# A change to a kernel

A Trainium2 kernel in raw Bass. Each change is traced through the code before it is run; then its result is given, and at the end why.

## The inputs

From the reference program:

~~~python
D_MODEL = 1024
BATCH = 1
SEQ = 512
DEPTH = 1
NSA_HEADS = 8
NSA_GROUPS = 2
HEADS_PER_GROUP = NSA_HEADS // NSA_GROUPS
HEAD_DIM = 64
NSA_WIDTH = NSA_HEADS * HEAD_DIM
KV_WIDTH = NSA_GROUPS * HEAD_DIM
CMP_BLOCK = 32
CMP_STRIDE = 16
CMP_HIDDEN = 256
SEL_BLOCK = 64
SEL_TOPK = 16
WINDOW = 512
Q_BLOCK = 64
ROPE_THETA = 10000.0
FORCED_SCORE = 1.0e4
NEG = -1.0e30
S5_WIDTH = D_MODEL // 2
S5_GROUP = 16
S5_GROUPS = S5_WIDTH // S5_GROUP
S5_STATE = 64
DT_MIN = 1.0e-3
DT_MAX = 1.0e-1
N_BRANCHES = 2
RMS_EPS = 1.0e-6
D_IN = NSA_WIDTH + 6 * KV_WIDTH + 3 * NSA_HEADS + NSA_WIDTH + 2 * S5_WIDTH + N_BRANCHES * D_MODEL
kernel_name = "hybrid_nsa_s5_gated_block"
~~~

The reference program's inputs, by name, type and shape:

~~~text
x: float32 [1, 512, 1024]
norm_g: float32 [1, 1024]
w_in: float32 [1, 1024, 4888]
cmp_pos_k: float32 [1, 32, 64]
cmp_pos_v: float32 [1, 32, 64]
cmp_w1_k: float32 [1, 2048, 256]
cmp_w2_k: float32 [1, 256, 64]
cmp_w1_v: float32 [1, 2048, 256]
cmp_w2_v: float32 [1, 256, 64]
s5_lam_re: float32 [1, 32, 64]
s5_lam_im: float32 [1, 32, 64]
s5_log_dt: float32 [1, 32]
s5_b_re: float32 [1, 32, 64, 16]
s5_b_im: float32 [1, 32, 64, 16]
s5_c_re: float32 [1, 32, 16, 64]
s5_c_im: float32 [1, 32, 16, 64]
s5_d: float32 [1, 512]
w_glu: float32 [1, 512, 512]
b_glu: float32 [1, 512]
w_proj_nsa: float32 [1, 512, 1024]
w_proj_s5: float32 [1, 512, 1024]
w_out: float32 [1, 1024, 1024]
final_g: float32 [1024]
~~~

## The kernel

This version passes the check below. Parts that the changes do not touch are left out, as marked.

~~~python
from contextlib import ExitStack
import concourse.bass as bass
from concourse import mybir
F32 = mybir.dt.float32
F32R = mybir.dt.float32r
ALU = mybir.AluOpType
ACT = mybir.ActivationFunctionType
AX_X = mybir.AxisListType.X
P = 128
T, D = 512, 1024
NT = T // P
KT = D // P
HEADS, GROUPS, DH = 8, 2, 64
HPG = HEADS // GROUPS
NC = 32
S5W = 512
SG, SC, SN = 32, 16, 64
CH = 4
NCH = T // CH
RUN, NRUN = 8, NCH // 8
RUN2 = 4
GP = SG // 2
EPS = 1.0e-6
BIG = 1.0e30
TWO_PI = 6.283185307179586
MAGIC = 12582912.0
PI_A, PI_B = 6.28125, 0.0019340515136718750
PI_C = TWO_PI - PI_A - PI_B
COL = dict(q=0, kc=512, vc=640, ksl=768, vsl=896, kwi=1024, vwi=1152, gl=1280, gn=1304, u=1816, gs=2328,
           mga=2840, mgb=3864)
VAL_N = 2 * P + 3 * HEADS
NRAW, NSPLIT = 3, 2
BLK = 1024
def weight_blocks():
    b = [(f"u{t}", 1) for t in range(4)] + [(f"q{t}", 1) for t in range(4)]
    b += [(n, 1) for n in ("ksl", "kwi", "kc", "vc", "val0", "val1", "val2")]
    b += [(f"w1k{i}", 0) for i in range(4)] + [(f"w1v{i}", 0) for i in range(4)]
    b += [(n, 1) for n in ("gs0", "gs1", "gs2", "gs3", "gn0", "gn1", "glu0", "gn2", "glu1", "gn3")]
    for dp in range(4):
        b += [(f"pb{dp}", 1), (f"mgb{2 * dp}", 1), (f"mgb{2 * dp + 1}", 1)]
        b += [(f"pa{dp}", 1), (f"mga{2 * dp}", 1), (f"mga{2 * dp + 1}", 1)]
    b += [(f"wo{q}_{h}", 1) for q in range(4) for h in range(2)]
    return b
F_LOW_AFTER = ["gn2", "glu1", "gn3", "pb0"]
O_LOW_AFTER = ["gn2", "gn3", "mgb0", "mgb1"]
def two_tiles(step, steps):
    k = steps.index(step)
    return 2 * k, 2 * k + 1
TILE_SETS = ((3,), (0, 1), (2,))
def attention_steps():
    return [(r, b, tiles) for r in range(HPG) for b in range(2) for tiles in TILE_SETS]
def width(tiles):
    return sum(P * (i + 1) for i in tiles)
def tile_offsets(tiles):
    return [(i, width(tiles[:k])) for k, i in enumerate(tiles)]
VAL_KT = [(0, 3), (3, 6), (6, 8)]
FILL = dict(gn0=(0, 3), gn1=(5, 8), glu0=(10, 11), glu1=(12, 13), gn2=(15, 18), glu2=(19, 20), glu3=(21, 22), gn3=(24, 26))
def fill_pieces():
    at = {}
    for job, (s0, s1) in FILL.items():
        n = 4 if job[:3] == "glu" else KT
        cuts = [n * k // (s1 - s0 + 1) for k in range(s1 - s0 + 2)]
        for k in range(s1 - s0 + 1):
            at[s0 + k] = (job, cuts[k], cuts[k + 1])
    return at
D_TERM_AT, GELU_AT, Z_SPLIT_AT = (4, 5), (5, 6), (6, 7)
LAG = 3
def bank_plan():
    uses, reads, jobs = [0] * 8, [0] * 8, {}
    def use(job, bank, nreads=1, nfills=1):
        before = reads[bank]
        uses[bank] += nfills
        reads[bank] += nreads
        jobs[job] = (bank, before, uses[bank], reads[bank])
    ring = [0]
    def pj(job, nreads=1, banks=tuple(range(8))):
        use(job, banks[ring[0] % len(banks)], nreads)
        ring[0] += 1
    for kt in range(KT):
# ... lines 80 to 115 left out
    NS = len(steps)
# ... lines 117 to 126 left out
        for job in FILL:
# ... lines 128 to 131 left out
        for kind in ("B", "MB", "A", "MA"):
            for d in (2 * dp, 2 * dp + 1):
                pj(f"{kind}{d}")
    for q in range(4):
        for m in range(2):
            pj(f"W{q}_{m}")
    return jobs
def build_program(nc, a, out):
    blocks = weight_blocks()
    block_at = {n: k for k, (n, _) in enumerate(blocks)}
# ... lines 142 to 148 left out
    NS = len(steps)
    pieces = fill_pieces()
    rows_before = [2 * sum(len(t) for _, _, t in steps[:s]) for s in range(NS + 1)]
    J = bank_plan()
    ctx = ExitStack()
    with ctx:
        def sb(name, shape, dt=F32):
            return ctx.enter_context(nc.sbuf_tensor(name, shape, dt))
        def shared(name, size, *sets):
            made = {}
            for tensors in sets:
                with ExitStack() as once:
                    for n, shape, dt in tensors:
                        made[n] = once.enter_context(nc.sbuf_tensor(n, shape, dt))
            sb(name, [P, size])
            return made
        hT_hi = sb("hT_hi", [P, KT, T], F32R)
        hT_lo = sb("hT_lo", [P, KT, T], F32R)
        raw = sb("raw", [P, NRAW, BLK])
        w_hi = sb("w_hi", [P, NSPLIT, BLK], F32R)
        w_lo = sb("w_lo", [P, NSPLIT, BLK], F32R)
# ... lines 170 to 173 left out
        x_sb, u_perm, probT, r_sb = (m[n] for n in ("x_sb", "u_perm", "probT", "r_sb"))
        qr = sb("qr", [P, HPG, T])
# ... lines 176 to 179 left out
        bb, kr, gfin = m["bb"], m["kr"], m["gfin"]
# ... lines 181 to 191 left out
        W, pb_sb, U_sh, Y_sb, oT_hi, oT_lo = (
            m[n] for n in ("W", "pb_sb", "U_sh", "Y_sb", "oT_hi", "oT_lo"))
# ... lines 194 to 198 left out
        b_rows, E, WT, prob, m_hi = m["b_rows"], (m["E_re"], m["E_nim"]), m["WT"], m["prob"], m["m_hi"]
# ... lines 200 to 203 left out
        X, z_hi, z_lo, m_lo = m["X"], m["z_hi"], m["z_lo"], m["m_lo"]
# ... lines 205 to 210 left out
        TT, yT, f_hi, f_lo = (m[n] for n in ("TT", "yT", "f_hi", "f_lo"))
# ... lines 212 to 222 left out
        CT = sb("CT", [P, 2, GP, SC])
# ... lines 224 to 242 left out
        rms = sb("rms", [P, 6, NT])
        ssq4 = sb("ssq4", [P, NT, 4])
        bank = [ctx.enter_context(nc.psum_tensor(f"bank{i}", [P, 512], F32)) for i in range(8)]
# ... lines 246 to 250 left out
        def power_table(tile, n):
            first, count = table_at[n]
            return tile[:, first:first + 2 * count * GP].rearrange("p (r k q) -> p r k q", r=2, k=count)
        pw_sb, pq_sb, ps_sb = (power_table(powers_sb, n) for n in ("pw", "pq", "ps"))
        pw, pq, ps = (power_table(bank[7], n) for n in ("pw", "pq", "ps"))
        def sem(name):
            return ctx.enter_context(nc.semaphore(name))
# ... lines 258 to 263 left out
        hi_done, lo_done, part_used = (sem(n) for n in ("w_hi_done", "w_lo_done", "w_part_used"))
# ... lines 265 to 277 left out
        bias_done, th_done, f_split, oT_split, m_split, r_done, fin_sq, fin_var, fin_sqrt, rg_done, root_done, stored = (sem(n) for n in (
            "half_bias_done", "tanh_done", "f_split", "oT_split", "merged_split", "residual_done", "final_squares", "final_variance",
            "final_sqrt", "times_gain", "final_root", "stored"))
        y_ready = [sem(f"out{i}_ready") for i in range(NT)]
        zhi_done, fhi_done = sem("z_hi_done"), sem("f_hi_done")
        kc_zero = sem("kcT_zeroed")
        ohi_done = sem("oT_hi_done")
        inv_done = sem("inverse_root_done")
        u_scr = nc.dram_tensor("u_scratch", (S5W, CH, NCH), F32, kind="Internal").ap()
        y_scr = nc.dram_tensor("y_scratch", (S5W, CH, NCH), F32, kind="Internal").ap()
        w4 = W[:, :, :, :].rearrange("p (q r) e c -> p r q e c", r=2)
        def bk(job):
            return bank[J[job][0]]
        def open_bank(eng, job):
            b, before, _, _ = J[job]
            if before:
                eng.wait_ge(drained[b], before)
        def fill(ins, job):
            ins.then_inc(filled[J[job][0]], 1)
        def wait_fill(eng, job):
            b, _, fills, _ = J[job]
            eng.wait_ge(filled[b], fills)
        def drain(ins, job):
            ins.then_inc(drained[J[job][0]], 1)
        def wait_drained(eng, job):
            b, _, _, reads = J[job]
            eng.wait_ge(drained[b], reads)
        def last_job(name):
# ... lines 306 to 312 left out
                return f"M{base[2].upper()}{n}"
            if name[:3] == "w1k" or name[:3] == "w1v":
                return f"H{name[2].upper()}" if name[3] == "3" else None
            if name[:2] == "wo":
                return f"W{name[2]}_1" if name[4] == "1" else None
            if base == "val":
                return f"V{NT - 1}" if n == "2" else None
            return name
        part_at = {n: k + 1 for k, n in enumerate(n for n, _ in blocks if last_job(n) is None)}
        def wait_used(eng, name):
            if last_job(name) is None:
                eng.wait_ge(part_used, part_at[name])
            else:
                wait_fill(eng, last_job(name))
        raw_count, count = {}, [0] * NRAW
        for k, (n, _) in enumerate(blocks):
            count[k % NRAW] += 32 if n[:3] == "val" or n[:2] in ("gn", "pa") else 16
            raw_count[n] = count[k % NRAW]
        def slot(name):
            return split_at[name] % NSPLIT
        def block_source(name):
            w_in = a["w_in"][0]
            if name[:3] == "w1k" or name[:3] == "w1v":
                w, i = a["cmp_w1_" + name[2]][0], int(name[3])
                return w.rearrange("(kt p) n -> p kt n", p=P)[:, 4 * i:4 * i + 4, :], (4, 256)
            if name[:3] == "glu":
                i = int(name[3])
                return a["w_glu"][0].rearrange("(kt p) n -> p kt n", p=P)[:, :, 256 * i:256 * i + 256], (4, 256)
            if name[:2] in ("pa", "pb"):
                w, i = a["w_proj_nsa" if name[1] == "a" else "w_proj_s5"][0], int(name[2])
                return w.rearrange("(kt p) n -> p kt n", p=P)[:, :, 256 * i:256 * i + 256], (4, 256)
            if name[:2] == "wo":
                q, h = int(name[2]), int(name[4])
                w = a["w_out"][0].rearrange("(kt p) n -> p kt n", p=P)
                return w[:, 4 * h:4 * h + 4, 256 * q:256 * q + 256], (4, 256)
            w = w_in.rearrange("(kt p) n -> p kt n", p=P)
            base = name.rstrip("0123456789")
            n = int(name[len(base):] or 0)
            if base == "val":
                k0, k1 = VAL_KT[n]
                return w[:, k0:k1, :], (k1 - k0, VAL_N)
            return w[:, :, COL[base] + P * n:COL[base] + P * n + P], (KT, P)
        def view(buf, s, dims):
            return buf[:, s, 0:dims[0] * dims[1]].rearrange("p (k n) -> p k n", n=dims[1])
        def wdims(name):
            return block_source(name)[1]
        ctx.enter_context(nc.allow_non_contiguous_dma(reason="small parameter vectors, one element per partition"))
        block = ctx.enter_context(nc.Block())
        @block.sync
        def _(sp):
            for i in range(NT):
                sp.dma_start(x_sb[:, i, :], a["x"][0, P * i:P * i + P, :]).then_inc(x_in[i], 16)
            def u_to_scratch():
                for t in range(4):
                    wait_drained(sp, f"u{t}")
                    sp.dma_start(u_scr[P * t:P * t + P], u_perm[:, t]).then_inc(u_out, 16)
            def u_from_scratch():
                sp.wait_ge(u_out, 64)
                for m in range(4):
                    wait_drained(sp, f"WT{m}")
                wait_drained(sp, "KR")
                by_pos = u_scr.rearrange("(q r c) s k -> r s c q k", r=2, c=SC)
                for par in range(2):
                    for e in range(CH):
                        row = SN * par + SC * e
                        sp.dma_start(U_sh[row:row + SC], by_pos[par, CH - 1 - e]).then_inc(u_in, 16)
            def y_through_scratch():
                for m in range(8):
                    wait_drained(sp, f"Y{m}")
                by_pos = y_scr.rearrange("(q r c) s k -> r s c q k", r=2, c=SC)
                for par in range(2):
                    for j in range(CH):
                        row = SN * par + SC * j
                        sp.dma_start(by_pos[par, j], Y_sb[row:row + SC]).then_inc(y_out, 16)
                sp.wait_ge(y_out, 16 * 2 * CH)
                sp.dma_start(yT[:, :, :], y_scr.rearrange("(t p) s k -> p t (s k)", p=P)).then_inc(y_in, 16)
            def load(dst, src, s):
                sp.dma_start(dst, src).then_inc(s, 16)
            def parameter_rows():
                sp.dma_start(dt_in[0:GP, :], a["s5_log_dt"][0].rearrange("(q r) -> q r", r=2)).then_inc(dt_row_in, 16)
                for r, n in enumerate(("s5_lam_re", "s5_lam_im")):
                    sp.dma_start(par_rows[0:GP, r, :], a[n][0].rearrange("(q r) p -> q (r p)", r=2)).then_inc(rows_in, 16)
                for r, n in enumerate(("cmp_pos_k", "cmp_pos_v")):
                    sp.dma_start(par_rows[0:GP, 3 + r, :], a[n][0].rearrange("(k j) d -> k (j d)", j=2)).then_inc(rows_in, 16)
                for r, n in enumerate(("s5_d", "b_glu")):
                    sp.dma_start(par_rows[0:4, 5 + r, :], a[n][0].rearrange("(t p) -> t p", p=P)).then_inc(rows_in, 16)
                for r, n in enumerate(("s5_b_re", "s5_b_im")):
                    sp.dma_start(b_rows[0:GP, r], a[n][0].rearrange("(q r) p c -> q (r p) c", r=2)).then_inc(b_in, 16)
            def small_loads():
                for r, n in enumerate(("s5_c_re", "s5_c_im")):
                    load(c_nat[:, r], a[n][0].rearrange("g c p -> (g c) p").rearrange("(t q) p -> q t p", q=P), c_in)
                load(shift[:, :, :], a["shift"], consts_in)
                load(rope[:, :, :], a["rope"], consts_in)
                load(causal[:, :], a["causal"], consts_in)
                load(cmask[:, :, :, :], a["cmask"], consts_in)
                for r, n in enumerate("kv"):
                    load(w2[:, r], a["cmp_w2_" + n][0].rearrange("(h p) d -> p h d", p=P), cmp_in)
            for k, (name, split) in enumerate(blocks):
# ... lines 411 to 444 left out
                if name == "pb1":
                    sp.wait_ge(oT_split, 4)
                    sp.dma_start(r_sb[:, :, :], a["x"][0].rearrange("(i p) d -> p i d", p=P)).then_inc(x_again, 16)
                    sp.dma_start(gfin[:, :], a["final_g"].partition_broadcast(P)).then_inc(gfin_in, 16)
            for i in range(NT):
                sp.wait_ge(y_ready[i], 1)
                sp.dma_start(out[0, P * i:P * i + P, :], r_sb[:, i, :]).then_inc(stored, 16)
            sp.wait_ge(stored, 16 * NT)
        @block.gpsimd
        def _(pl):
            pl.wait_ge(dt_row_in, 16)
            nc.gpsimd.tensor_copy(par_rows[0:GP, 2, :].rearrange("p (r n) -> p r n", r=2),
                                  dt_in[0:GP, :].unsqueeze(2).broadcast_to((GP, 2, SN))).then_inc(dt_spread, 1)
            nc.gpsimd.memset(flat_k[:, :, :, NC - 1:NC], 0.0).then_inc(flat_zero, 1)
            nc.gpsimd.memset(kcT[:, :, :], 0.0).then_inc(kc_zero, 1)
            nc.gpsimd.memset(flat_v[:, :, :, NC - 1:NC], 0.0).then_inc(flat_zero, 1)
            def low_part(lo, whole, hi, tiles, ready, signal):
                for t in tiles:
                    pl.wait_ge(ready, t + 1)
                    nc.gpsimd.tensor_tensor(lo[:, t, :], whole[:, t, :], hi[:, t, :].bitcast(F32),
                                            ALU.subtract).then_inc(signal, 1)
            for j, name in enumerate(split_names):
                if j == 0:
                    pl.wait_ge(xs_done, NT - 1)
                pl.wait_ge(hi_done, j + 1)
                dims, k = wdims(name), block_at[name]
                w = view(raw, k % NRAW, dims)
                nc.gpsimd.tensor_tensor(view(w_lo, j % NSPLIT, dims), w, view(w_hi, j % NSPLIT, dims).bitcast(F32),
                                        ALU.subtract).then_inc(lo_done, 1)
                if name == "glu0":
                    low_part(z_lo, z, z_hi, range(4), zhi_done, z_split)
                if name in O_LOW_AFTER:
                    c = O_LOW_AFTER.index(name)
                    pl.wait_ge(ohi_done, c + 1)
                    nc.gpsimd.tensor_tensor(oT_lo[:, c, :], tmp[:, 1, :], oT_hi[:, c, :].bitcast(F32),
                                            ALU.subtract).then_inc(oT_split, 1)
                if name in F_LOW_AFTER:
                    low_part(f_lo, z, f_hi, [F_LOW_AFTER.index(name)], fhi_done, f_split)
                if name == "val0":
                    wait_fill(pl, "KR")
                    nc.gpsimd.memset(v_blk[:, :, :], 0.0).then_inc(vz_done, 1)
        @block.scalar
        def _(ac):
            ac.dma_start(ident[:, :], a["ident"]).then_inc(ident_in, 16)
            ac.dma_start(g_in[:, :], a["norm_g"][0].rearrange("(k p) -> p k", p=P)).then_inc(g_in_loaded, 16)
            def split_hi(j):
                name = split_names[j]
                dims, k = wdims(name), block_at[name]
                ac.wait_ge(raw_full[k % NRAW], raw_count[name])
                if j >= NSPLIT:
                    wait_used(ac, split_names[j - NSPLIT])
                nc.scalar.activation(view(w_hi, j % NSPLIT, dims), view(raw, k % NRAW, dims), ACT.Copy)\
                    .then_inc(hi_done, 1)
            def after(name):
                if split_at[name] + NSPLIT < len(split_names):
                    split_hi(split_at[name] + NSPLIT)
            def evacuate(job, dst, src, func=ACT.Copy, **kw):
                wait_fill(ac, job)
                drain(nc.scalar.activation(dst, src, func, **kw), job)
            ac.wait_ge(ident_in, 16)
            nc.scalar.activation(rms[:, 5, 0:2], ident[:, 0:2], ACT.Sqrt)
            def square(i):
                ac.wait_ge(x_in[i], 16)
                junk = (qr, qn)[i // 2][:, 2 * (i % 2):2 * (i % 2) + 2, :].rearrange("p a b -> p (a b)")
                nc.scalar.activation(junk, x_sb[:, i, :], ACT.Square, accum_out=rms[:, 0, i:i + 1]).then_inc(ssq_done, 1)
            def root(m):
                two = slice(2 * m, 2 * m + 2)
                ac.wait_ge(var_done, m + 1)
                nc.scalar.activation(rms[:, 2, two], rms[:, 1, two], ACT.Sqrt).then_inc(sqrt_done, 1)
            for i in range(3):
                square(i)
# ... lines 516 to 518 left out
            split_hi(0)
            ac.wait_ge(inv_done, 2)
            nc.scalar.activation(x_sb[:, 3, :], x_sb[:, 3, :], ACT.Copy, scale=rms[:, 3, 3:4]).then_inc(xs3_done, 1)
            ac.wait_ge(g_in_loaded, 16)
            for kt in range(KT):
                wait_fill(ac, f"xT{kt}")
                nc.scalar.activation(hT_hi[:, kt, :], bk(f"xT{kt}")[:, :], ACT.Copy, scale=g_in[:, kt:kt + 1])\
                    .then_inc(hhi_done, 1)
            split_hi(1)
            wait_drained(ac, "PAR")
            nc.scalar.activation(s5p[:, 0, :], pcol[:, 2 * GP:3 * GP], ACT.Exp).then_inc(s5_dt, 1)
            ac.wait_ge(s5_arg, 1)
            nc.scalar.activation(s5p[:, 3, :], s5p[:, 1, :], ACT.Exp).then_inc(s5_act, 1)
            nc.scalar.activation(s5p[:, 4, :], s5p[:, 2, :], ACT.Sin).then_inc(s5_act, 1)
            nc.scalar.activation(s5p[:, 5, :], s5p[:, 2, :], ACT.Sin, scale=0.5).then_inc(s5_act, 1)
            for t in range(4):
                evacuate(f"u{t}", u_perm[:, t].rearrange("p s (j m) -> p s j m", m=NRUN),
                         bk(f"u{t}")[:, :].rearrange("p (m j s) -> p s j m", s=CH, j=RUN))
                after(f"u{t}")
            ac.wait_ge(bb_built, 2)
            for ri in range(2):
                for par in range(2):
# ... lines 541 to 579 left out
            for m in range(2):
                ac.wait_ge(cs_done, m + 1)
                e = e_cmp[:, 2 * m:2 * m + 2]
                nc.scalar.activation(e, e, ACT.Exp, scale=-1.0).then_inc(ce_done, 1)
            for m in range(8):
                evacuate(f"Y{m}", Y_sb[:, 2 * m:2 * m + 2, :].rearrange("p a b -> p (a b)"), bk(f"Y{m}")[:, 0:2 * NCH])
# ... lines 586 to 588 left out
            def tanh_free(user):
                if tanh_user[0]:
                    wait_drained(ac, tanh_user[0])
                tanh_user[0] = user
            def fill_part(job):
                kind, t = job[:-1], int(job[-1])
                wait_fill(ac, job)
                tanh_free(job)
                bias = half_bias[:, t:t + 1] if kind == "glu" else 0.0
                nc.scalar.activation(tmp[:, 0, :], bk(job)[:, :], ACT.Tanh, scale=0.5, bias=bias).then_inc(th_done, 1)
                if kind != "glu":
                    after(job)
                elif t % 2:
                    after(f"glu{t // 2}")
            def copy_probs(w):
                n = width(steps[w][2])
                if w >= 2:
                    ac.wait_ge(pv_done, 2 * (w - 1))
                evacuate(f"PT1_{w}", probT[:, 2 * (w % 2) + 1, 0:n], bk(f"PT1_{w}")[:, 0:n])
            ac.wait_ge(bias_done, 1)
            for s in range(NS + LAG + 1):
                w = s - LAG
                if 0 <= w < NS:
                    copy_probs(w)
                if s < NS:
                    for g in range(GROUPS):
                        wait_drained(ac, f"S{g}_{s}")
                        for k, (i, c) in enumerate(tile_offsets(steps[s][2])):
                            pi = prob[:, s % 4, g, c:c + P * (i + 1)]
                            nc.scalar.activation(pi, pi, ACT.Exp, scale=-1.0, bias=nmax[:, s % 4, g, k:k + 1],
                                                 accum_out=den[:, s % 4, g, k:k + 1]).then_inc(e_done, 1)
                if s in GELU_AT:
                    for t in two_tiles(s, GELU_AT):
                        ac.wait_ge(yd_done, t + 1)
                        nc.scalar.activation(z[:, t, :].rearrange("p (m j s) -> p s j m", s=CH, j=RUN),
                                             yT[:, t, :].rearrange("p (s j m) -> p s j m", j=RUN, m=NRUN),
# ... lines 625 to 627 left out
            for dp in range(4):
                for kind, user in (("MB", "B"), ("MA", "A")):
                    for d in (2 * dp, 2 * dp + 1):
                        if d % 2 == 0:
                            after(f"p{user.lower()}{dp}")
                        wait_fill(ac, f"{kind}{d}")
                        tanh_free(f"{user}{d}")
                        drain(nc.scalar.activation(tmp[:, 0, :], bk(f"{kind}{d}")[:, :], ACT.Tanh, scale=0.5), f"{kind}{d}")
                        after(f"mg{user.lower()}{d}")
            nc.scalar.activation(rms[:, 5, 2:4], ident[:, 0:2], ACT.Sqrt)
            for q in range(4):
                after(f"wo{q}_0")
                after(f"wo{q}_1")
                for m in range(2):
                    for i in (2 * m, 2 * m + 1):
                        ac.wait_ge(r_done, 2 * q + m + 1)
                        junk = (qr, z)[q // 2][:, 2 * (q % 2) + m, 256 * (i % 2):256 * (i % 2) + 256]
                        nc.scalar.activation(junk, r_sb[:, i, 256 * q:256 * q + 256], ACT.Square,
                                             accum_out=ssq4[:, i, q:q + 1]).then_inc(fin_sq, 1)
                    if q == 3:
                        ac.wait_ge(fin_var, m + 1)
                        two = slice(2 * m, 2 * m + 2)
                        nc.scalar.activation(rms[:, 2, two], rms[:, 1, two], ACT.Sqrt).then_inc(fin_sqrt, 1)
            for m in range(2):
                i = 2 * m + 1
                ac.wait_ge(rg_done, 4 + m)
                ac.wait_ge(root_done, m + 1)
                nc.scalar.activation(r_sb[:, i, :], r_sb[:, i, :], ACT.Copy, scale=rms[:, 3, i:i + 1]).then_inc(y_ready[i], 1)
        @block.tensor
        def _(pe):
            def mm3(dst, w, x, first, last):
                nc.tensor.matmul(dst, w[0], x[1], start=first, stop=False, skip_group_check=True)
                nc.tensor.matmul(dst, w[1], x[0], start=False, stop=False, skip_group_check=True)
                return nc.tensor.matmul(dst, w[0], x[0], start=False, stop=last, skip_group_check=True)
            def weights(name):
                pe.wait_ge(lo_done, split_at[name] + 1)
                dims = wdims(name)
                return [view(w, slot(name), dims) for w in (w_hi, w_lo)]
            def hT(kt, cols=slice(0, T)):
                return hT_hi[:, kt, cols], hT_lo[:, kt, cols]
            def channel_major(job, name, wait_hT=False, kts=(0, KT)):
                w = weights(name)
                if kts[0] == 0:
                    open_bank(pe, job)
                for kt in range(*kts):
                    if wait_hT:
                        wait_drained(pe, f"xT{kt}")
                    ins = mm3(bk(job)[:, :], [v[:, kt, :] for v in w], hT(kt), kt == 0, kt == KT - 1)
                if kts[1] == KT:
                    fill(ins, job)
            def half_block(job, name, x, cols, kts=(0, 4)):
                w = weights(name)
                if kts[0] == 0:
                    open_bank(pe, job)
                for kt in range(*kts):
                    ins = mm3(bk(job)[:, :], [v[:, kt, cols:cols + P] for v in w], [v[:, kt, :] for v in x], kt == 0, kt == 3)
                if kts[1] == 4:
                    fill(ins, job)
            def four_transposes(job, sources):
                open_bank(pe, job)
                for n, src in enumerate(sources):
                    ins = nc.tensor.transpose(bk(job)[:, P * n:P * n + P], src, ident[:, :])
                fill(ins, job)
# ... lines 691 to 853 left out
            def scores(s):
                r, b, tiles = steps[s]
                for g in range(GROUPS):
                    open_bank(pe, f"S{g}_{s}")
                for i, c in tile_offsets(tiles):
                    n = P * (i + 1)
                    for g in range(GROUPS):
                        rows = slice(DH * g, DH * g + DH)
                        ins = nc.tensor.matmul(bk(f"S{g}_{s}")[:, c:c + n], qr[rows, r, P * i:P * i + P],
                                               kr[rows, b, 0:n], start=True, stop=True, skip_group_check=True)
                        if i == tiles[-1]:
                            fill(ins, f"S{g}_{s}")
            def blocks_of(tiles):
                return [(kt, [(i, c) for i, c in tile_offsets(tiles) if i >= kt]) for kt in range(tiles[-1] + 1)]
# ... lines 868 to 929 left out
                    half_block(f"A{d}", f"pa{dp}", (oT_hi, oT_lo), P * (d % 2))
                for d in (2 * dp, 2 * dp + 1):
                    channel_major(f"MA{d}", f"mga{d}")
            for q in range(4):
                for h in range(2):
                    w = weights(f"wo{q}_{h}")
                    for m in range(2):
                        job = f"W{q}_{m}"
                        if h == 0:
                            open_bank(pe, job)
                        for ii in range(2):
                            i = 2 * m + ii
                            for kk in range(4):
                                kt = 4 * h + kk
                                pe.wait_ge(m_split, kt + 1) if q == 0 and m == 0 and ii == 0 else None
                                x = [v[:, kt, P * i:P * i + P] for v in (m_hi, m_lo)]
                                ins = mm3(bk(job)[:, 256 * ii:256 * ii + 256], x, [v[:, kk, :] for v in w],
                                          kt == 0 and ii == 0, kt == KT - 1)
                        if h == 1:
                            fill(ins, job)
                    if h == 0:
                        ins.then_inc(part_used, 1)
        @block.vector
        def _(ve):
            V = nc.vector
            chain = [0]
            def link(ins):
                chain[0] += 1
                ins.then_inc(dve, 1)
                ve.wait_ge(dve, chain[0])
            def tt(o, x, y, op):
                link(V.tensor_tensor(o, x, y, op))
            def ts(o, x, s1, s2, op0, op1=None):
                link(V.tensor_scalar(o, x, s1, s2, op0, op1) if op1 is not None else V.tensor_scalar(o, x, s1, None, op0))
            def stt(o, x, s, y, op0, op1):
                link(V.scalar_tensor_tensor(out=o, in0=x, scalar=s, in1=y, op0=op0, op1=op1))
            MUL, ADD, SUB = ALU.mult, ALU.add, ALU.subtract
            def variance(signal, i0, i1):
                V.tensor_scalar(rms[:, 1, i0:i1], rms[:, 0, i0:i1], 1.0 / D, EPS, MUL, ADD).then_inc(signal, 1)
            def inverse_root(signal_sqrt, count, i0, i1, signal):
                var, root, inv, t = (rms[:, n, i0:i1] for n in (1, 2, 3, 4))
                ve.wait_ge(signal_sqrt, count)
                link(V.reciprocal(inv, root))
                tt(t, inv, inv, MUL)
                tt(t, t, var, MUL)
                ts(t, t, -0.5, 1.5, MUL, ADD)
                V.tensor_tensor(inv, inv, t, MUL).then_inc(signal, 1)
                ve.wait_ge(signal, count)
            for m in range(2):
# ... lines 979 to 981 left out
                for i in (0, 1) if m == 0 else (2,):
                    V.tensor_scalar(x_sb[:, i, :], x_sb[:, i, :], rms[:, 3, i:i + 1], None, MUL).then_inc(xs_done, 1)
            ve.wait_ge(g_in_loaded, 16)
            for kt in range(KT):
# ... lines 986 to 1029 left out
            def per_channel(v):
                return v.unsqueeze(2).broadcast_to((P, GP, SC))
# ... lines 1032 to 1057 left out
            def products(n, re, im, cross, qs):
                shape = (P, GP // 2, n, SC)
                size = GP // 2 * n * SC
                pr, pi = (pw[:, r, 0:n, qs].rearrange("p k q -> p q k").unsqueeze(3).broadcast_to(shape) for r in range(2))
                xr, xi = (v[:, qs].unsqueeze(2).broadcast_to(shape) for v in (re, im))
                pa, pb = (t[:, 0:size].rearrange("p (q k c) -> p q k c", q=GP // 2, k=n) for t in (sx_a, pb_sb))
                link(V.tensor_tensor(pa, pr, xi if cross else xr, MUL))
                link(V.tensor_tensor(pb, pi, xr if cross else xi, MUL))
                return pa, pb
# ... lines 1067 to 1075 left out
            def build_e():
                for cross, op in ((False, ADD), (True, SUB)):
                    for h, qs in enumerate(halves):
                        pa, pb = products(CH, CT[:, 0], CT[:, 1], cross, qs)
                        V.tensor_tensor(E[int(cross)][:, qs], pa, pb, op).then_inc(e_built, 1)
                        ve.wait_ge(e_built, 2 * int(cross) + h + 1)
# ... lines 1082 to 1128 left out
            def per_group(v, width):
                return v.unsqueeze(1).unsqueeze(3).broadcast_to((P, 2, GP, width))
            def step(dst, src, power, width):
                n = 2 * GP * width
                ta, tb = (t[:, 0:n].rearrange("p (r b c) -> p r b c", r=2, b=GP) for t in (sx_a, sx_b))
                tt(ta, src, per_group(power[0], width), MUL)
                tt(tb, src, per_group(power[1], width), MUL)
                tt(dst, dst, ta, ADD)
                tt(dst[:, 0], dst[:, 0], tb[:, 1], SUB)
                tt(dst[:, 1], dst[:, 1], tb[:, 0], ADD)
# ... lines 1139 to 1222 left out
            def gate_pair(c):
                job = f"O{c}"
                ve.wait_ge(pv_done, 12 * (c + 1))
                wait_drained(ve, f"gn{c}")
                if c > 0:
                    ve.wait_ge(oT_split, c)
                drain(V.tensor_tensor(tmp[:, 1, :], bk(job)[:, :], sg_nsa[:, c % 2, :], MUL), job)
                wait_drained(ve, job)
                V.tensor_copy(oT_hi[:, c, :], tmp[:, 1, :]).then_inc(ohi_done, 1)
# ... lines 1232 to 1235 left out
            def masked(s, g):
                job = f"S{g}_{s}"
                wait_fill(ve, job)
                for k, (i, c) in enumerate(tile_offsets(steps[s][2])):
                    n = P * (i + 1)
                    drain(V.tensor_tensor_reduce(prob[:, s % 4, g, c:c + n], bk(job)[:, c:c + n], causal[:, T - n:T], 1.0,
                                                 3.0e38, ADD, ALU.min, nmax[:, s % 4, g, k:k + 1]), job)
            def copy_probs(w):
                n = width(steps[w][2])
                wait_fill(ve, f"PT0_{w}")
                if w >= 2:
                    ve.wait_ge(pv_done, 2 * (w - 1))
                drain(V.tensor_copy(probT[:, 2 * (w % 2), 0:n], bk(f"PT0_{w}")[:, 0:n]), f"PT0_{w}")
            def normalise(s):
                r, b, tiles = steps[s]
                ve.wait_ge(e_done, rows_before[s + 1])
                n = len(tiles)
                link(V.reciprocal(coef[:, s % 4, :, 0:n], den[:, s % 4, :, 0:n]))
                for g in range(GROUPS):
                    for k, (i, c) in enumerate(tile_offsets(tiles)):
                        pi = prob[:, s % 4, g, c:c + P * (i + 1)]
                        V.tensor_scalar(pi, pi, coef[:, s % 4, g, k:k + 1], gate[:, i, HPG * g + r, 1 + b:2 + b], MUL, MUL)\
                         .then_inc(p_done, 1)
# ... lines 1259 to 1286 left out
            for dp in range(4):
# ... lines 1288 to 1292 left out
                for d in (2 * dp, 2 * dp + 1):
# ... lines 1294 to 1300 left out
                    link(V.tensor_copy(m_hi[:, d, :], tmp[:, 3, :]))
                    V.tensor_tensor(m_lo[:, d, :], tmp[:, 3, :], m_hi[:, d, :].bitcast(F32), SUB).then_inc(m_split, 1)
                    ve.wait_ge(m_split, d + 1)
            ve.wait_ge(x_again, 16)
            ve.wait_ge(gfin_in, 16)
            def residual(q, m):
                job = f"W{q}_{m}"
                wait_fill(ve, job)
                r2 = r_sb[:, 2 * m:2 * m + 2, 256 * q:256 * q + 256]
                V.scalar_tensor_tensor(out=r2, in0=bk(job)[:, :].rearrange("p (i c) -> p i c", i=2), scalar=0.125,
                                       in1=r2, op0=MUL, op1=ADD).then_inc(r_done, 1)
            def times_gain(q, tiles):
                r = r_sb[:, tiles, 256 * q:256 * q + 256]
                n = tiles.stop - tiles.start
                V.tensor_tensor(r, r, gfin[:, 256 * q:256 * q + 256].unsqueeze(1).broadcast_to((P, n, 256)), MUL)\
                 .then_inc(rg_done, 1)
            for q in range(3):
                for m in range(2):
                    residual(q, m)
                ve.wait_ge(fin_sq, 4 * (q + 1))
                times_gain(q, slice(0, NT))
            residual(3, 0)
            for m in range(2):
                two = slice(2 * m, 2 * m + 2)
                ve.wait_ge(fin_sq, 12 + 2 * (m + 1))
                link(V.tensor_reduce(rms[:, 0, two], ssq4[:, two, :], AX_X, ALU.add))
                variance(fin_var, two.start, two.stop)
                times_gain(3, two)
                inverse_root(fin_sqrt, m + 1, two.start, two.stop, root_done)
                if m == 0:
                    residual(3, 1)
                i = 2 * m
                ve.wait_ge(rg_done, 4 + m)
                V.tensor_scalar(r_sb[:, i, :], r_sb[:, i, :], rms[:, 3, i:i + 1], None, MUL).then_inc(y_ready[i], 1)
def shape_constants():
    import numpy as np
    f = np.float32
    half = DH // 2
    inv_freq = f(10000.0) ** (-np.arange(half, dtype=f) / f(half))
    ang = np.arange(T, dtype=f)[None, :] * inv_freq[:, None]
    cos, sin = np.cos(ang).astype(f), np.sin(ang).astype(f)
    cos2, sin2 = np.tile(cos, (4, 1)), np.tile(np.concatenate([sin, -sin]), (2, 1))
    rope = np.stack([cos2 * f(-0.125), sin2 * f(-0.125), cos2, sin2], axis=1)
    causal = np.zeros((P, T), f)
    q, k = np.arange(P)[:, None], np.arange(P)[None, :]
    causal[:, T - P:] = np.where(k > q, f(BIG), f(0))
    t = (np.arange(NT)[None, :] * P + np.arange(P)[:, None])[:, :, None]
    c = np.arange(NC)[None, None, :]
    seen = (16 * c + 31 <= t) & (c < NC - 1)
    cmask = np.stack([seen.astype(f), np.where(seen, f(0), f(BIG))], axis=1)
    half_of = np.arange(P) // SN
    shift = np.stack([np.eye(P, k=SC * (CH - 1 - j), dtype=f) * (half_of[:, None] == half_of[None, :]) for j in range(CH - 1)],
                     axis=1).astype(f)
    return {"ident": np.eye(P, dtype=f), "shift": shift, "rope": rope.astype(f), "causal": causal, "cmask": cmask}
_INS = ["x", "norm_g", "w_in", "cmp_pos_k", "cmp_pos_v", "cmp_w1_k", "cmp_w2_k", "cmp_w1_v", "cmp_w2_v", "s5_lam_re",
        "s5_lam_im", "s5_log_dt", "s5_b_re", "s5_b_im", "s5_c_re", "s5_c_im", "s5_d", "w_glu", "b_glu", "w_proj_nsa",
        "w_proj_s5", "w_out", "final_g"]
def kernel(**inputs):
# ... lines 1359 to 1364 left out
    for name, v in given.items():
        v = np.ascontiguousarray(v)
        arrays[f"in_{name}"] = v
        args[name] = nc.dram_tensor(f"in_{name}", v.shape, mybir.dt.from_np(v.dtype), kind="ExternalInput").ap()
    out = nc.dram_tensor("out_0", (1, T, D), F32, kind="ExternalOutput").ap()
# ... lines 1370 to 1373 left out
~~~

## The check

Each version is built for the chip and then run in the instruction-level simulator with its race detector on. The run must end, and the outputs must be finite and agree with the reference within bounds. A version can fail by a data race, a semaphore race, a deadlock, NaN or inf, wrong values, a read of memory that it has not written, or a refusal by the build. The simulator fills memory that was never written with NaN and refuses most reads of bytes that still belong to an earlier tile.

## Change 1, to the kernel above

~~~diff
--- before.py
+++ after.py
@@ -39,7 +39,8 @@
     for dp in range(4):
         b += [(f"pb{dp}", 1), (f"mgb{2 * dp}", 1), (f"mgb{2 * dp + 1}", 1)]
         b += [(f"pa{dp}", 1), (f"mga{2 * dp}", 1), (f"mga{2 * dp + 1}", 1)]
-    b += [(f"wo{q}_{h}", 1) for q in range(4) for h in range(2)]
+    b += [(f"wa{n}", 1) for n in range(4)]
+    b += [(f"wo{q}_{h}", 1) for q in (2, 3) for h in range(2)]
     return b
 F_LOW_AFTER = ["gn2", "glu1", "gn3", "pb0"]
 O_LOW_AFTER = ["gn2", "gn3", "mgb0", "mgb1"]
@@ -132,9 +133,12 @@
         for kind in ("B", "MB", "A", "MA"):
             for d in (2 * dp, 2 * dp + 1):
                 pj(f"{kind}{d}")
-    for q in range(4):
-        for m in range(2):
-            pj(f"W{q}_{m}")
+    for i in range(NT):
+        pj(f"WA{i}")
+    for m in range(2):
+        pj(f"W2_{m}")
+    for i in range(NT):
+        pj(f"W3_{i}")
     return jobs
 def build_program(nc, a, out):
     blocks = weight_blocks()
@@ -278,7 +282,8 @@
         bias_done, th_done, f_split, oT_split, m_split, r_done, fin_sq, fin_var, fin_sqrt, rg_done, root_done, stored = (sem(n) for n in (
             "half_bias_done", "tanh_done", "f_split", "oT_split", "merged_split", "residual_done", "final_squares", "final_variance",
             "final_sqrt", "times_gain", "final_root", "stored"))
-        y_ready = [sem(f"out{i}_ready") for i in range(NT)]
+        y_ready = [sem(f"out{i}_low_ready") for i in range(NT)]
+        y_high_ready = [sem(f"out{i}_high_ready") for i in range(NT)]
         zhi_done, fhi_done = sem("z_hi_done"), sem("f_hi_done")
         kc_zero = sem("kcT_zeroed")
         ohi_done = sem("oT_hi_done")
@@ -313,8 +318,12 @@
                 return f"M{base[2].upper()}{n}"
             if name[:3] == "w1k" or name[:3] == "w1v":
                 return f"H{name[2].upper()}" if name[3] == "3" else None
-            if name[:2] == "wo":
-                return f"W{name[2]}_1" if name[4] == "1" else None
+            if base == "wa":
+                return f"WA{NT - 1}" if n == "3" else None
+            if name[:3] == "wo2":
+                return "W2_1" if name[4] == "1" else None
+            if name[:3] == "wo3":
+                return f"W3_{NT - 1}"
             if base == "val":
                 return f"V{NT - 1}" if n == "2" else None
             return name
@@ -341,6 +350,9 @@
             if name[:2] in ("pa", "pb"):
                 w, i = a["w_proj_nsa" if name[1] == "a" else "w_proj_s5"][0], int(name[2])
                 return w.rearrange("(kt p) n -> p kt n", p=P)[:, :, 256 * i:256 * i + 256], (4, 256)
+            if name[:2] == "wa":
+                n = int(name[2])
+                return a["w_out"][0].rearrange("(kt p) n -> p kt n", p=P)[:, 2 * n:2 * n + 2, 0:512], (2, 512)
             if name[:2] == "wo":
                 q, h = int(name[2]), int(name[4])
                 w = a["w_out"][0].rearrange("(kt p) n -> p kt n", p=P)
@@ -356,6 +368,11 @@
             return buf[:, s, 0:dims[0] * dims[1]].rearrange("p (k n) -> p k n", n=dims[1])
         def wdims(name):
             return block_source(name)[1]
+        def split_views(name):
+            dims = wdims(name)
+            if name == "wo3_1":
+                return [f[:, 0:2, :].rearrange("p a t -> p (a t)").rearrange("p (k n) -> p k n", n=dims[1]) for f in (f_hi, f_lo)]
+            return [view(w, slot(name), dims) for w in (w_hi, w_lo)]
         ctx.enter_context(nc.allow_non_contiguous_dma(reason="small parameter vectors, one element per partition"))
         block = ctx.enter_context(nc.Block())
         @block.sync
@@ -448,8 +465,10 @@
                     sp.dma_start(gfin[:, :], a["final_g"].partition_broadcast(P)).then_inc(gfin_in, 16)
             for i in range(NT):
                 sp.wait_ge(y_ready[i], 1)
-                sp.dma_start(out[0, P * i:P * i + P, :], r_sb[:, i, :]).then_inc(stored, 16)
-            sp.wait_ge(stored, 16 * NT)
+                sp.dma_start(out[0, P * i:P * i + P, 0:512], r_sb[:, i, 0:512]).then_inc(stored, 16)
+                sp.wait_ge(y_high_ready[i], 1)
+                sp.dma_start(out[0, P * i:P * i + P, 512:1024], r_sb[:, i, 512:1024]).then_inc(stored, 16)
+            sp.wait_ge(stored, 2 * 16 * NT)
         @block.gpsimd
         def _(pl):
             pl.wait_ge(dt_row_in, 16)
@@ -467,9 +486,8 @@
                 if j == 0:
                     pl.wait_ge(xs_done, NT - 1)
                 pl.wait_ge(hi_done, j + 1)
-                dims, k = wdims(name), block_at[name]
-                w = view(raw, k % NRAW, dims)
-                nc.gpsimd.tensor_tensor(view(w_lo, j % NSPLIT, dims), w, view(w_hi, j % NSPLIT, dims).bitcast(F32),
+                hi, lo = split_views(name)
+                nc.gpsimd.tensor_tensor(lo, view(raw, block_at[name] % NRAW, wdims(name)), hi.bitcast(F32),
                                         ALU.subtract).then_inc(lo_done, 1)
                 if name == "glu0":
                     low_part(z_lo, z, z_hi, range(4), zhi_done, z_split)
@@ -491,9 +509,11 @@
                 name = split_names[j]
                 dims, k = wdims(name), block_at[name]
                 ac.wait_ge(raw_full[k % NRAW], raw_count[name])
-                if j >= NSPLIT:
+                if name == "wo3_1":
+                    wait_fill(ac, "B7")
+                elif j >= NSPLIT:
                     wait_used(ac, split_names[j - NSPLIT])
-                nc.scalar.activation(view(w_hi, j % NSPLIT, dims), view(raw, k % NRAW, dims), ACT.Copy)\
+                nc.scalar.activation(split_views(name)[0], view(raw, k % NRAW, dims), ACT.Copy)\
                     .then_inc(hi_done, 1)
             def after(name):
                 if split_at[name] + NSPLIT < len(split_names):
@@ -635,24 +655,27 @@
                         drain(nc.scalar.activation(tmp[:, 0, :], bk(f"{kind}{d}")[:, :], ACT.Tanh, scale=0.5), f"{kind}{d}")
                         after(f"mg{user.lower()}{d}")
             nc.scalar.activation(rms[:, 5, 2:4], ident[:, 0:2], ACT.Sqrt)
-            for q in range(4):
-                after(f"wo{q}_0")
-                after(f"wo{q}_1")
-                for m in range(2):
-                    for i in (2 * m, 2 * m + 1):
-                        ac.wait_ge(r_done, 2 * q + m + 1)
-                        junk = (qr, z)[q // 2][:, 2 * (q % 2) + m, 256 * (i % 2):256 * (i % 2) + 256]
-                        nc.scalar.activation(junk, r_sb[:, i, 256 * q:256 * q + 256], ACT.Square,
-                                             accum_out=ssq4[:, i, q:q + 1]).then_inc(fin_sq, 1)
-                    if q == 3:
-                        ac.wait_ge(fin_var, m + 1)
-                        two = slice(2 * m, 2 * m + 2)
-                        nc.scalar.activation(rms[:, 2, two], rms[:, 1, two], ACT.Sqrt).then_inc(fin_sqrt, 1)
-            for m in range(2):
-                i = 2 * m + 1
-                ac.wait_ge(rg_done, 4 + m)
-                ac.wait_ge(root_done, m + 1)
-                nc.scalar.activation(r_sb[:, i, :], r_sb[:, i, :], ACT.Copy, scale=rms[:, 3, i:i + 1]).then_inc(y_ready[i], 1)
+            def square(n, i, cols):
+                junk = (qr, z)[n % 2][:, i, 0:cols.stop - cols.start]
+                nc.scalar.activation(junk, r_sb[:, i, cols], ACT.Square, accum_out=ssq4[:, i, n:n + 1]).then_inc(fin_sq, 1)
+            for n in range(4):
+                after(f"wa{n}")
+            for i in range(NT):
+                ac.wait_ge(r_done, i + 1)
+                square(0, i, slice(0, 512))
+            after("wo2_0")
+            after("wo2_1")
+            for i in range(NT):
+                ac.wait_ge(r_done, NT + 1 + i // 2)
+                square(1, i, slice(512, 768))
+            for i in range(NT):
+                ac.wait_ge(r_done, NT + 3 + i)
+                square(2, i, slice(768, 1024))
+                ac.wait_ge(fin_var, i + 1)
+                nc.scalar.activation(rms[:, 2, i:i + 1], rms[:, 1, i:i + 1], ACT.Sqrt).then_inc(fin_sqrt, 1)
+                ac.wait_ge(root_done, i + 1)
+                nc.scalar.activation(r_sb[:, i, 512:1024], r_sb[:, i, 512:1024], ACT.Copy, scale=rms[:, 3, i:i + 1])\
+                    .then_inc(y_high_ready[i], 1)
         @block.tensor
         def _(pe):
             def mm3(dst, w, x, first, last):
@@ -661,8 +684,7 @@
                 return nc.tensor.matmul(dst, w[0], x[0], start=False, stop=last, skip_group_check=True)
             def weights(name):
                 pe.wait_ge(lo_done, split_at[name] + 1)
-                dims = wdims(name)
-                return [view(w, slot(name), dims) for w in (w_hi, w_lo)]
+                return split_views(name)
             def hT(kt, cols=slice(0, T)):
                 return hT_hi[:, kt, cols], hT_lo[:, kt, cols]
             def channel_major(job, name, wait_hT=False, kts=(0, KT)):
@@ -930,25 +952,43 @@
                     half_block(f"A{d}", f"pa{dp}", (oT_hi, oT_lo), P * (d % 2))
                 for d in (2 * dp, 2 * dp + 1):
                     channel_major(f"MA{d}", f"mga{d}")
-            for q in range(4):
-                for h in range(2):
-                    w = weights(f"wo{q}_{h}")
-                    for m in range(2):
-                        job = f"W{q}_{m}"
-                        if h == 0:
-                            open_bank(pe, job)
-                        for ii in range(2):
-                            i = 2 * m + ii
-                            for kk in range(4):
-                                kt = 4 * h + kk
-                                pe.wait_ge(m_split, kt + 1) if q == 0 and m == 0 and ii == 0 else None
-                                x = [v[:, kt, P * i:P * i + P] for v in (m_hi, m_lo)]
-                                ins = mm3(bk(job)[:, 256 * ii:256 * ii + 256], x, [v[:, kk, :] for v in w],
-                                          kt == 0 and ii == 0, kt == KT - 1)
-                        if h == 1:
-                            fill(ins, job)
+            def merged(kt, i):
+                return [v[:, kt, P * i:P * i + P] for v in (m_hi, m_lo)]
+            for n in range(4):
+                w = weights(f"wa{n}")
+                for i in range(NT):
+                    if n == 0:
+                        open_bank(pe, f"WA{i}")
+                    for kk in range(2):
+                        kt = 2 * n + kk
+                        if i == 0:
+                            pe.wait_ge(m_split, kt + 1)
+                        ins = mm3(bk(f"WA{i}")[:, :], merged(kt, i), [v[:, kk, :] for v in w], kt == 0, kt == KT - 1)
+                    if n == 3:
+                        fill(ins, f"WA{i}")
+                if n < 3:
+                    ins.then_inc(part_used, 1)
+            for h in range(2):
+                w = weights(f"wo2_{h}")
+                for m in range(2):
+                    job = f"W2_{m}"
                     if h == 0:
-                        ins.then_inc(part_used, 1)
+                        open_bank(pe, job)
+                    for ii in range(2):
+                        for kk in range(4):
+                            kt = 4 * h + kk
+                            ins = mm3(bk(job)[:, 256 * ii:256 * ii + 256], merged(kt, 2 * m + ii), [v[:, kk, :] for v in w],
+                                      kt == 0 and ii == 0, kt == KT - 1)
+                    if h == 1:
+                        fill(ins, job)
+                if h == 0:
+                    ins.then_inc(part_used, 1)
+            w = weights("wo3_0"), weights("wo3_1")
+            for i in range(NT):
+                open_bank(pe, f"W3_{i}")
+                for kt in range(KT):
+                    ins = mm3(bk(f"W3_{i}")[:, 0:256], merged(kt, i), [v[:, kt % 4, :] for v in w[kt // 4]], kt == 0, kt == KT - 1)
+                fill(ins, f"W3_{i}")
         @block.vector
         def _(ve):
             V = nc.vector
@@ -1303,35 +1343,34 @@
                     ve.wait_ge(m_split, d + 1)
             ve.wait_ge(x_again, 16)
             ve.wait_ge(gfin_in, 16)
-            def residual(q, m):
-                job = f"W{q}_{m}"
+            def residual(job, tiles, cols):
                 wait_fill(ve, job)
-                r2 = r_sb[:, 2 * m:2 * m + 2, 256 * q:256 * q + 256]
-                V.scalar_tensor_tensor(out=r2, in0=bk(job)[:, :].rearrange("p (i c) -> p i c", i=2), scalar=0.125,
+                n, width = tiles.stop - tiles.start, cols.stop - cols.start
+                r2 = r_sb[:, tiles, cols]
+                V.scalar_tensor_tensor(out=r2, in0=bk(job)[:, 0:n * width].rearrange("p (i c) -> p i c", i=n), scalar=0.125,
                                        in1=r2, op0=MUL, op1=ADD).then_inc(r_done, 1)
-            def times_gain(q, tiles):
-                r = r_sb[:, tiles, 256 * q:256 * q + 256]
-                n = tiles.stop - tiles.start
-                V.tensor_tensor(r, r, gfin[:, 256 * q:256 * q + 256].unsqueeze(1).broadcast_to((P, n, 256)), MUL)\
-                 .then_inc(rg_done, 1)
-            for q in range(3):
-                for m in range(2):
-                    residual(q, m)
-                ve.wait_ge(fin_sq, 4 * (q + 1))
-                times_gain(q, slice(0, NT))
-            residual(3, 0)
+            def times_gain(tiles, cols):
+                r = r_sb[:, tiles, cols]
+                n, width = tiles.stop - tiles.start, cols.stop - cols.start
+                V.tensor_tensor(r, r, gfin[:, cols].unsqueeze(1).broadcast_to((P, n, width)), MUL).then_inc(rg_done, 1)
+            for i in range(NT):
+                residual(f"WA{i}", slice(i, i + 1), slice(0, 512))
             for m in range(2):
-                two = slice(2 * m, 2 * m + 2)
-                ve.wait_ge(fin_sq, 12 + 2 * (m + 1))
-                link(V.tensor_reduce(rms[:, 0, two], ssq4[:, two, :], AX_X, ALU.add))
-                variance(fin_var, two.start, two.stop)
-                times_gain(3, two)
-                inverse_root(fin_sqrt, m + 1, two.start, two.stop, root_done)
-                if m == 0:
-                    residual(3, 1)
-                i = 2 * m
-                ve.wait_ge(rg_done, 4 + m)
-                V.tensor_scalar(r_sb[:, i, :], r_sb[:, i, :], rms[:, 3, i:i + 1], None, MUL).then_inc(y_ready[i], 1)
+                ve.wait_ge(fin_sq, 2 * m + 2)
+                times_gain(slice(2 * m, 2 * m + 2), slice(0, 512))
+            for m in range(2):
+                residual(f"W2_{m}", slice(2 * m, 2 * m + 2), slice(512, 768))
+            ve.wait_ge(fin_sq, 2 * NT)
+            times_gain(slice(0, NT), slice(512, 768))
+            for i in range(NT):
+                residual(f"W3_{i}", slice(i, i + 1), slice(768, 1024))
+                ve.wait_ge(fin_sq, 2 * NT + i + 1)
+                link(V.tensor_reduce(rms[:, 0, i:i + 1], ssq4[:, i:i + 1, 0:3], AX_X, ALU.add))
+                variance(fin_var, i, i + 1)
+                times_gain(slice(i, i + 1), slice(768, 1024))
+                ve.wait_ge(rg_done, 4 + i)
+                inverse_root(fin_sqrt, i + 1, i, i + 1, root_done)
+                V.tensor_scalar(r_sb[:, i, 0:512], r_sb[:, i, 0:512], rms[:, 3, i:i + 1], None, MUL).then_inc(y_ready[i], 1)
 def shape_constants():
     import numpy as np
     f = np.float32
~~~

### Trace

1. The diff, hunk by hunk.
 - `weight_blocks`: eight `wo` blocks become `wa0..wa3`, `wo2_0`, `wo2_1`, `wo3_0`, `wo3_1`.
 - `bank_plan`: eight `W{q}_{m}` jobs become ten: `WA0..3`, `W2_0`, `W2_1`, `W3_0..3`.
 - Semaphores: `y_ready` is renamed, `y_high_ready` is added.
 - `last_job`, `block_source`: entries for `wa`, `wo2`, `wo3`.
 - `split_views`: `wo3_1` goes to `f_hi`/`f_lo`, tiles 0:2.
 - Sync: each output tile leaves in two stores.
 - GpSimd and ScalarE: splits go through `split_views`; `wo3_1` waits on `B7`.
 - ScalarE tail: squares over three column ranges, root and scaling per tile.
 - TensorE: new matmul loops for `WA`, `W2`, `W3`.
 - VectorE: `residual`, `times_gain` and the tail loop are rewritten.

2. Block count and raw ring. There were 8 tail blocks and there are 4+4=8 now, so `block_at` keeps its residues modulo 3. The prefix rule in `raw_count` gives `wa` 16. The loader's own lines are left out and are not judged. A `wa` view is (2,512) = 1024 elements, exactly `BLK`.

3. Does `part_used` match `part_at`? The tail names with `last_job` None are `wa0`, `wa1`, `wa2` and `wo2_0`. TensorE increments after n=0,1,2 (`if n < 3`) and after h=0 of `wo2`. That makes four names and four increments, in the same order.

4. Split schedule on ScalarE. `after("wa0")` splits `wa2` once `wa0` is used, and `after("wa1")` splits `wa3`. `after("wa2")` splits `wo2_0`, and `after("wa3")` splits `wo2_1` after the fill of `WA3`. Besides their split weights, the `WA` matmuls need only `m_split` up to 8 and the four opened banks, so this chain has no dependence on a later ScalarE instruction. `after("wo2_0")` splits `wo3_0` after `part_used`, and `after("wo2_1")` splits `wo3_1` after `B7`.

5. Is writing `f_hi`/`f_lo` for `wo3_1` safe? `f[:, 0:2, :]` flattens to 2*512=1024 elements, viewed as (4,256). The last fill among the `B` jobs is `B7`. ScalarE waits for it, and GpSimd writes `f_lo` only after `hi_done`, which follows. The `B` matmul lines are left out, but `A{d}` reads `oT_hi, oT_lo`, and the pairing of `f` with `B` fits the wait. Nothing printed contradicts it.

6. Junk buffers: `square(0,i)` writes `qr[:, i, 0:512]` and `square(2,i)` writes `qr[:, i, 0:256]`. VectorE passes `fin_sq` >= 8 before the `r_done` 7 that `square(2,0)` awaits, so the two are ordered.

7. Counts in the tail. `r_done` runs `WA` 1..4, `W2` 5..6, `W3` 7..10, and ScalarE waits i+1, then 5 + i//2, then 7+i. `fin_sq` runs 4, 8, then 9+i. `rg_done` runs 2, 3, then 4+i. All match. `variance` is not linked to `tt(t, t, var, MUL)`, but the `fin_sqrt` wait orders them through ScalarE. ScalarE scales columns 512:1024 after `root_done`, which VectorE raises after its `rg_done` wait; VectorE scales 0:512. The column ranges are disjoint, and each store waits for its own half.

8. Operands: `WA` outputs are 512 fp32 columns, one full 2 KiB bank, which the Trainium skill's PSUM page allows for one matmul. Each `WA{i}` opens its own bank with `start` at kt==0 only. `W3` writes 256 columns, and `residual` reads `0:n*width` = 0:256. `W2` reads 2*256=512. `tensor_reduce` takes `ssq4[:, i:i+1, 0:3]`, whose three columns are all written by then.

9. Bank ring. `pj` takes `banks[ring[0] % len(banks)]` over eight banks and then adds one to the ring. Call the bank of `WA0` b. Then `WA1..3` take b+1..b+3, `W2_0` b+4, `W2_1` b+5, `W3_0` b+6, `W3_1` b+7, `W3_2` b+8 = b, and `W3_3` b+1 (modulo 8). The old eight tail jobs filled the ring exactly once and no tail bank was reopened. Now two are.

10. What does reopening need? `use` stores `before = reads[bank]`, after `reads[bank] += nreads` for every earlier job. With R the reads on bank b before `WA0`, `WA0` raises the plan to R+1, so `J["W3_2"]` has before = R+1. `open_bank(pe, "W3_2")` then runs `eng.wait_ge(drained[b], before)`, that is, at least R+1.

11. Who raises `drained[b]` for `WA0`? Its only reader is `residual("WA0", ...)`, which ends in `op0=MUL, op1=ADD).then_inc(r_done, 1)`. The `drain(...)` helper is not around it, and no other printed tail line drains a `WA` job. ScalarE's squares read `r_sb`, not the bank. So is R itself reached with something to spare? Earlier jobs on b were the ring's previous turn, `B6` there, and a spare increment would break every earlier count. `drained[b]` therefore stops at R.

12. Following it forward: TensorE runs `W3_0` (b+6, last planned read by `MA6`) and `W3_1` (b+7, `MA7`), whose drains come from the gating stage. At i=2 it waits for `drained[b]` >= R+1 and stops. `W3_2` is never filled, so VectorE blocks in `residual("W3_2")`. ScalarE then blocks on `r_done` >= 9, and sync blocks on `y_ready[2]`. The same would hold for `W3_3` on b+1.

13. Weighing: the new stores, splits and scalings close by their waits, with `f_hi` reuse the riskiest of them, held by the `B7` fill. The bank wait of step 12 is unmet on every schedule, and no earlier race or bad operand was found. The forecast is a hang at `open_bank(pe, "W3_2")`.

Verdict before the run: it deadlocks (chance of passing: 4 in 100).

### Result

The version deadlocked.

~~~text
DeadlockException: Deadlock detected!
simulate(): machine quiescent with 52 timeline(s) still parked — deadlock:
  core 0 I-1042: parked on SemWait { wait: SyncWait { sync_type: semaphore, id: 176, ant_name: Some("residual_done"), wait_mode: sem_ge_imm, wait_value: Some(9), wait_reg: None }, receive_overhead_ns: 8 }
  core 0 I-263: parked on SemWait { wait: SyncWait { sync_type: semaphore, id: 185, ant_name: Some("out2_low_ready"), wait_mode: sem_ge_imm, wait_value: Some(1), wait_reg: None }, receive_overhead_ns: 0 }
  core 0 I-3715: parked on SemWait { wait: SyncWait { sync_type: semaphore, id: 109, ant_name: Some("bank1_drained"), wait_mode: sem_ge_imm, wait_value: Some(41), wait_reg: None }, receive_overhead_ns: 29 }
[cut]
~~~

## Trying a fix

Step 11 found this fault: `residual` raises `r_done` but never `drained`. The message's `bank1_drained` >= 41 fits `open_bank(pe, "W3_2")`, so R is 40; `residual_done` >= 9 is ScalarE at tile 2, and `out2_low_ready` >= 1 is sync.

~~~diff
--- before.py
+++ after.py
@@ -662,13 +662,13 @@
                 after(f"wa{n}")
             for i in range(NT):
-                ac.wait_ge(r_done, i + 1)
+                wait_drained(ac, f"WA{i}")
                 square(0, i, slice(0, 512))
             after("wo2_0")
             after("wo2_1")
             for i in range(NT):
-                ac.wait_ge(r_done, NT + 1 + i // 2)
+                wait_drained(ac, f"W2_{i // 2}")
                 square(1, i, slice(512, 768))
             for i in range(NT):
-                ac.wait_ge(r_done, NT + 3 + i)
+                wait_drained(ac, f"W3_{i}")
                 square(2, i, slice(768, 1024))
                 ac.wait_ge(fin_var, i + 1)
@@ -1348,6 +1348,6 @@
                 n, width = tiles.stop - tiles.start, cols.stop - cols.start
                 r2 = r_sb[:, tiles, cols]
-                V.scalar_tensor_tensor(out=r2, in0=bk(job)[:, 0:n * width].rearrange("p (i c) -> p i c", i=n), scalar=0.125,
-                                       in1=r2, op0=MUL, op1=ADD).then_inc(r_done, 1)
+                drain(V.scalar_tensor_tensor(out=r2, in0=bk(job)[:, 0:n * width].rearrange("p (i c) -> p i c", i=n), scalar=0.125,
+                                             in1=r2, op0=MUL, op1=ADD), job)
             def times_gain(tiles, cols):
                 r = r_sb[:, tiles, cols]
~~~

Each tail job now gives its bank the one read that `bank_plan` counts, so `W3_2` and `W3_3` open after the residuals of `WA0` and `WA1`. ScalarE waits for the same residuals through `drained`. The second increment on a reused bank follows `fin_sq` >= 8, hence the first wait. Left are an off count in left-out lines or a race in the final tiles that the hang hid; both look unlikely. Chance of passing: 88 in 100.

The patched version passed the check.

The run confirms that the added drains let the tail finish; the patched version was not run on a chip. The patch cures the fault and adds no order beyond the bank waits that the change already makes: ScalarE waits for the same residuals as before. It gives up nothing of the change. `r_done` is left without a use in the printed lines, and its entry in the semaphore tuple could be removed. No run tested the hunks apart.

## Why change 1 failed

The deciding rule comes from the code: a `wait_ge` needs as many increments as it names, so every read that `bank_plan` counts and a later `open_bank` waits for needs its own `drain`. Before the change the residuals were undrained too, but the eight `W` jobs used each bank once, and no later job waited for their planned reads. The Trainium skill's page on debugging hangs lists unsatisfiable semaphore waits as a cause, so a chip would likely hang too (not run).

The trace in hindsight. The forecast was right, and steps 9 to 12 decided it. Two steps rested on more than the printed lines. Step 5 took the readers of `f_hi` partly from left-out lines. Step 11 argued that a spare increment "would break every earlier count", which is a guess, since a `wait_ge` tolerates a surplus; the parked wait settles that no surplus made up for the missing increment. The pass of the patched version supports the new split, square and store counts. Its hunks leave the split and store counts alone and change only the semaphore that the residuals raise and the squares wait on.

To carry over. When a change adds jobs to a ring of banks, find which banks now come round again, and check that each planned read of the earlier job has a matching drain increment, or that the reuse waits for that read on another semaphore instead of the drain count.
